# A change to a kernel

A Trainium2 kernel in Tile. Each change is traced through the code before it is run; then its result is given, and at the end why.

## The inputs

From the reference program:

~~~python
D_MODEL = 1024
BATCH = 1
SEQ = 256
DEPTH = 2
N_HEADS = 8
KV_HEADS = 2
GROUP = N_HEADS // KV_HEADS
HEAD_DIM = 64
Q_DIM = N_HEADS * HEAD_DIM
KV_DIM = KV_HEADS * HEAD_DIM
WINDOW = 128
BLOCK = 128
NUM_BUCKETS = 32
MAX_DISTANCE = 128
CONV_DIM = 512
CONV_WIDTH = 31
N_BRANCHES = 2
GATE_DIM = N_BRANCHES * D_MODEL
IN_DIM = Q_DIM + 2 * KV_DIM + 2 * CONV_DIM + GATE_DIM
D_FF = 2816
PLE_DIM = 256
NEG_INF = -1e9
kernel_name = "hybrid_gated_swa_conformer_encoder"
_drawn_inputs = setup_inputs
def setup_inputs(seed: int = 0) -> dict:
    key = jax.random.key(seed)
    ks = jax.random.split(key, 26)
    f32 = jnp.float32
    def w(k, shape, fan_in):
        return jax.random.normal(k, shape, f32) * (fan_in ** -0.5)
    def gain(k, shape):
        return 1.0 + 0.02 * jax.random.normal(k, shape, f32)
    L, D = DEPTH, D_MODEL
    return {
        "x": jax.random.normal(ks[0], (BATCH, SEQ, D), f32),
        "p": jax.random.normal(ks[1], (DEPTH, BATCH, SEQ, PLE_DIM), f32),
        "rel_bias": 0.1 * jax.random.normal(ks[2], (NUM_BUCKETS, N_HEADS), f32),
        "norm_ffn1": gain(ks[3], (L, D)),
        "w_ffn1_in": w(ks[4], (L, D, 2 * D_FF), D),
        "w_ffn1_out": w(ks[5], (L, D_FF, D), D_FF),
        "norm_mix": gain(ks[6], (L, D)),
        "w_in": w(ks[7], (L, D, IN_DIM), D),
        "q_norm": gain(ks[8], (L, HEAD_DIM)),
        "k_norm": gain(ks[9], (L, HEAD_DIM)),
        "sink": 0.5 * jax.random.normal(ks[10], (L, N_HEADS), f32),
        "conv_w": w(ks[11], (L, CONV_WIDTH, CONV_DIM), CONV_WIDTH),
        "conv_b": 0.02 * jax.random.normal(ks[12], (L, CONV_DIM), f32),
        "conv_ln_g": gain(ks[13], (L, CONV_DIM)),
        "conv_ln_b": 0.02 * jax.random.normal(ks[14], (L, CONV_DIM), f32),
        "w_attn_out": w(ks[15], (L, Q_DIM, D), Q_DIM),
        "w_conv_out": w(ks[16], (L, CONV_DIM, D), CONV_DIM),
        "w_o": w(ks[17], (L, D, D), D),
        "norm_ffn2": gain(ks[18], (L, D)),
        "w_ffn2_in": w(ks[19], (L, D, 2 * D_FF), D),
        "w_ffn2_out": w(ks[20], (L, D_FF, D), D_FF),
        "norm_pe": gain(ks[21], (L, D)),
        "w_pe_gate": w(ks[22], (L, D, D), D),
        "w_pe_proj": w(ks[23], (L, PLE_DIM, D), PLE_DIM),
    }
def setup_inputs(seed=0):
    import zlib
    import numpy as np
    out = dict(_drawn_inputs(seed))
    spreads = {}
    factors = {'rel_bias': 8.0,
     'norm_ffn1': 5.686,
     'norm_mix': 6.101,
     'q_norm': 8.0,
     'k_norm': 8.0,
     'sink': 8.0,
     'conv_b': 14.215,
     'conv_ln_g': 18.909,
     'conv_ln_b': 24.563,
     'norm_ffn2': 6.232,
     'norm_pe': 64.0}
    for name, (base, spread) in spreads.items():
        noise = np.random.default_rng([zlib.crc32(name.encode()), seed]).standard_normal(out[name].shape)
        drawn = base * np.exp(spread * noise) if base else spread * noise
        out[name] = __import__('jax').numpy.asarray(drawn.astype(out[name].dtype))
    for name, factor in factors.items():
        out[name] = (out[name] * factor).astype(out[name].dtype)
    return out
~~~

## The kernel

This version passes the check below. Parts that the changes do not touch are left out, as marked.

~~~python
import math
from contextlib import ExitStack
import concourse.bass as bass
import concourse.tile as tile
from concourse import mybir
from concourse.masks import make_identity
from concourse._compat import with_exitstack
F32 = mybir.dt.float32
F32R = mybir.dt.float32r
AF = mybir.ActivationFunctionType
ALU = mybir.AluOpType
AX = mybir.AxisListType
P = 128
T = 256
D = 1024
KD = D // P
L = 2
FF = 2816
KF = FF // P
HD = 64
QD = 512
CD = 512
KC = CD // P
TAPS = 31
PAD = TAPS // 2
GROUP = 4
NH = 8
PLE = 256
NREL = 512
BUCKETS = 32
NEG = -1e9
LOOK = 6
RAW_BUFS = 5
DMA_SCRATCH = 4096
BACKGROUND = 800
WEIGHTS_LAG = 100
ATTN = 7
WARM, WAIT = 6, (0, 0, 0, 0, 2, 0, 0, 0)
W_BUFS = 7
ROW = 64
G0, G1, G2, G3 = 24, 16, 8, 8
PLACE = 4
QUARTERS = 4
SHARED = (5, 6, 8, 9, 11, 12, 14, 15)
class Weights:
    def __init__(self, tc, raw_pool, w_pool):
        self.tc, self.nc = tc, tc.nc
        self.raw_pool, self.w_pool = raw_pool, w_pool
        self.units, self.specs, self.shared = [], [], set()
        self.raw, self.ready, self.held, self.hooks = {}, {}, {}, []
        self.next_load = self.next_prep = self.next_get = 0
        self.behind = ()
        self.rest, self.pin, self.lag, self.cuts = 0, None, 0, ()
    def unit(self, k, n, sources):
        self.units.append((k, n, sources))
        return len(self.units) - 1
    def spec(self, k, n, pieces, place=0, shared=False):
        self.shared.add(len(self.specs) if shared else None)
        self.specs.append((k, n, pieces, False, place))
    def raw_spec(self, unit, k, c0, n):
        self.specs.append((k, n, [(unit, 0, c0, 0, n)], True, 0))
    def limit(self):
        held = [p[0] for s in self.specs[self.next_get : self.next_prep] if s[3] for p in s[2]]
        return min(held) + RAW_BUFS - 1 if held else len(self.units) - 1
    def load_upto(self, u):
        while self.next_load <= min(u, self.limit(), len(self.units) - 1):
            k, n, sources = self.units[self.next_load]
            t = self.raw_pool.tile([P, KD * 256], F32, name="raw", tag="raw")
            v = t[:, : k * n].rearrange("p (k n) -> p k n", n=n)
            for place, src in sources:
                self.nc.sync.dma_start(place(v), src)
                if self.next_load == 0:
                    self.between.pop(0)()
            self.raw[self.next_load] = v
            self.next_load += 1
    def prep_upto(self, i, calls=None):
        nc = self.nc
        while self.next_prep <= min(i, len(self.specs) - 1):
# ... lines 79 to 88 left out
            hi = self.w_pool.tile([P, KD * P + ROW], F32R, name="w_hi")
            lo = self.w_pool.tile([P, KD * P + ROW], F32R, name="w_lo")
# ... lines 91 to 105 left out
            for (a, b), (u, k0, s0, d0, w) in ((ab, p) for ab in zip(ends, ends[1:]) for p in pieces):
                hs, ls = hv[:, a:b, d0 : d0 + w], lv[:, a:b, d0 : d0 + w]
                src = self.raw[u][:, k0 + a : k0 + b, s0 : s0 + w]
                made = (
                    lambda hs=hs, src=src: nc.scalar.copy(out=hs, in_=src),
                    lambda hs=hs, ls=ls, src=src: nc.vector.tensor_tensor(
# ... lines 112 to 114 left out
                if calls is not None:
                    calls.extend(made)
                    continue
                parts = [call() for call in made]
                if self.pin:
                    for ins in parts:
# ... lines 121 to 123 left out
            self.next_prep += 1
    def later(self, n, fn):
        self.hooks.append((self.next_get + n - 1, fn))
    def unqueue(self):
        self.behind = ()
    def catch_up(self):
        self.rest = 0
    def finish(self):
        for _, fn in self.hooks:
            fn()
        self.hooks = []
    def get(self):
# ... lines 136 to 142 left out
        with ExitStack() as queue:
            for ins in self.behind:
                queue.enter_context(self.tc.issue_after(ins))
            self.prep_upto(i + LOOK - self.rest)
        self.tc.cur_priority = p0
        self.next_get += 1
        return self.ready.pop(i)
@with_exitstack
def encoder_kernel(ctx: ExitStack, tc: tile.TileContext, a: dict, out: bass.AP):
    nc = tc.nc
    PS = bass.MemoryType.PSUM
    const = ctx.enter_context(tc.tile_pool(name="const", bufs=1))
    raw_pool = ctx.enter_context(tc.tile_pool(name="raw_pool", bufs=RAW_BUFS))
    w_pool = ctx.enter_context(tc.tile_pool(name="w_pool", bufs=W_BUFS))
    gap0 = ctx.enter_context(tc.tile_pool(name="gap0", bufs=1))
    xp = ctx.enter_context(tc.tile_pool(name="xp", bufs=1))
    tmp = ctx.enter_context(tc.tile_pool(name="tmp", bufs=2))
    gap1 = ctx.enter_context(tc.tile_pool(name="gap1", bufs=1))
    edge = const.tile([P, 24], F32, name="edge")
    nc.gpsimd.memset(edge, 0.0)
    for gap, n in ((gap0, G0), (gap1, G1)):
        nc.gpsimd.memset(gap.tile([P, n], F32, name="gap"), 0.0)
    dram = ctx.enter_context(tc.tile_pool(name="dram", bufs=1, space=bass.MemoryType.DRAM))
    mmp = ctx.enter_context(tc.tile_pool(name="mmp", bufs=4, space=PS))
    atp = ctx.enter_context(tc.tile_pool(name="atp", bufs=2, space=PS))
    def mm_tile(name):
        return mmp.tile([P, 512], F32, name=name, tag="mm")
    def at_tile(name):
        return atp.tile([P, 1024], F32, name=name, tag="at")
    ones_d = const.tile([P, P], F32, name="ones_d")
    nc.gpsimd.memset(ones_d, 1.0 / D)
    ident = const.tile([P, P], F32, name="ident")
    make_identity(nc, ident)
    def work(n, bank):
        for _ in range(n):
            tc.keep_in_program_order(nc.tensor.matmul(bank[:, :P], ones_d, ones_d, start=True, stop=True))
    work(WARM, mm_tile("ps_warm"))
    x_ld = raw_pool.tile([P, 2, D], F32, name="x_ld", tag="raw")
    xv = a["x"][0].rearrange("(t p) d -> p t d", p=P)
    def load_x(i):
        s = slice(i * 256, (i + 1) * 256)
        nc.sync.dma_start(x_ld[:, :, s], xv[:, :, s])
# ... lines 185 to 187 left out
    par = const.tile([P, 96], F32, name="par")
    def load_params(tile_, rows, load):
        r0 = 0
        for name in rows:
            if name in ("q_norm", "k_norm"):
                for hf in range(2):
                    load(tile_[r0 : r0 + L, hf * HD : (hf + 1) * HD], a[name])
                r0 += L
                continue
            n = a[name].shape[1] // P
            load(tile_[r0 : r0 + L * n, :], a[name].rearrange("l (k p) -> (l k) p", p=P))
            r0 += L * n
    def place_params(tile_, rows, c0, tile_of):
        r0 = 0
        for name in rows:
            n = 1 if name in ("q_norm", "k_norm") else a[name].shape[1] // P
            col[name] = (c0 + r0, n)
            r0 += L * n
        ps = tile_of("ps_par")
        tc.keep_in_program_order(nc.tensor.transpose(ps[:, :r0], tile_[:r0, :], ident[:r0, :r0]))
        nc.scalar.copy(out=par[:, c0 : c0 + r0], in_=ps[:, :r0])
        return c0 + r0
    rows_first = const.tile([L * KD, P], F32, name="rows_first")
    load_params(rows_first, ("norm_ffn1",), nc.scalar.dma_start)
    ws = Weights(tc, raw_pool, w_pool)
    ws.between = [lambda i=i: load_x(i) for i in (2, 3)]
    def whole(v):
        return v
    def cols_unit(w, k, c0, n, cuts=()):
        src = w[: k * P, c0 : c0 + n].rearrange("(k p) n -> p k n", p=P)
        ends = (0, *cuts, k)
        return ws.unit(k, n, [
            (whole if not cuts else lambda v, a=a, b=b: v[:, a:b], src[:, a:b]) for a, b in zip(ends, ends[1:])
        ])
# ... lines 222 to 242 left out
    KGROUPS = [(0, 8), (8, 7), (15, 7)]
# ... lines 244 to 246 left out
        def conv_specs(j, n):
            uv = cols_unit(w, KD, c0 + j * P, n * P)
            ug = cols_unit(w, KD, c0 + CD + j * P, n * P)
            for c in range(n):
                ws.spec(KD, P, [(uv, 0, c * P, 0, P)])
                ws.spec(KD, P, [(ug, 0, c * P, 0, P)])
# ... lines 253 to 285 left out
    def pe_specs(l):
        up = cols_unit(a["w_pe_proj"][l], 2, 0, 1024)
        for c in range(2):
            ws.spec(2, 512, [(up, 0, c * 512, 0, 512)])
        for j in range(4):
            u = cols_unit(a["w_pe_gate"][l], KD, j * 256, 256)
            for c in range(2):
                if l == L - 1 and j == 3:
                    ws.spec(KC, 256, [(u, c * KC, 0, 0, 256)])
                else:
                    ws.spec(KD, P, [(u, 0, c * P, 0, P)])
# ... lines 297 to 301 left out
    ones_r = const.tile([P, P], F32R, name="ones_r")
    nc.gpsimd.tensor_copy(out=ones_r, in_=ones_d)
    eps6 = const.tile([P, 1], F32, name="eps6")
    nc.gpsimd.memset(eps6, 1e-6)
    eps5 = const.tile([P, 1], F32, name="eps5")
    nc.gpsimd.memset(eps5, 1e-5)
    def pcol(name, l, k):
        c0, n = col[name]
        return par[:, c0 + l * n + k : c0 + l * n + k + 1]
    def mm3(ps, w, x, first=True, last=True, k0=0, x_k0=0, n_k=None, cols=slice(0, P), pin=False):
        (wh, wl), (xh, xl) = w, x
        n_k = wh.shape[1] if n_k is None else n_k
        for k in range(n_k):
            kx = x_k0 + k
            f, e = first and k == 0, last and k == n_k - 1
            for wa, xa, a, b in ((wh, xh, f, False), (wh, xl, False, False), (wl, xh, False, e)):
                mm = nc.tensor.matmul(ps, wa[:, k0 + k, cols], xa[:, kx, :], start=a, stop=b)
                if pin:
                    tc.keep_in_program_order(mm)
    ALL = tuple((i, 0, KD) for i in range(3))
    def by_pass(ps, w, x, order=ALL, first=True, last=True):
        (wh, wl), (xh, xl) = w, x
        passes = ((wh, xh), (wh, xl), (wl, xh))
        steps = [(i, k) for i, k0, k1 in order for k in range(k0, k1)]
        for n, (i, k) in enumerate(steps):
            wa, xa = passes[i]
            mm = nc.tensor.matmul(
                ps, wa[:, k, :], xa[:, k, :], start=first and n == 0, stop=last and n == len(steps) - 1
            )
            tc.keep_in_program_order(mm)
    def pair(name, x, fresh, early=False):
        if early and fresh:
# ... lines 334 to 342 left out
        def start(c):
            w.append(ws.get())
            mm3(ps[:, c, :], w[c], x, last=False, n_k=KD - 1)
        def end():
            start(1)
            for c in range(2):
                mm3(ps[:, c, :], w[c], x, first=False, k0=KD - 1, x_k0=KD - 1, n_k=1)
        return ps, [lambda: start(0), end]
    x32 = xp.tile([P, KD, T], F32, name="x32", tag="x32")
    def rows(pool, k, name, **kw):
        t = pool.tile([P, k * T + ROW], F32R, name=name, **kw)
        return t[:, PLACE : PLACE + k * T].rearrange("p (k t) -> p k t", t=T)
    def new_x(tag, name):
        return tuple(rows(xp, KD, name + part, tag=tag + part) for part in "hl")
    pending = []
    def flush():
        while pending and gate.ready:
            pending.pop(0)()
    def flush_urgent():
        with tc.high_priority(offset=300):
            flush()
    def group(products, evac):
        for i, fn in enumerate(products):
            fn()
            if i == 0:
                flush()
        pending.append(evac)
    def rsqrt_of(ps, eps, name, **kw):
        sd = tmp.tile([P, T], F32, name="sd", bufs=1)
        nc.scalar.activation(out=sd, in_=ps, func=AF.Sqrt, bias=eps)
        r = tmp.tile([P, T], F32, name=name, **kw)
        nc.vector.reciprocal(out=r, in_=sd)
        return r
    def newton(r, v, n):
        t = tmp.tile([P, n], F32, name="nwt", tag=f"nwt{n}")
        nc.gpsimd.tensor_tensor(out=t, in0=r, in1=r, op=ALU.mult)
        nc.gpsimd.tensor_tensor(out=t, in0=t, in1=v, op=ALU.mult)
        nc.gpsimd.tensor_scalar(out=t, in0=t, scalar1=-0.5, scalar2=1.5, op0=ALU.mult, op1=ALU.add)
        nc.gpsimd.tensor_tensor(out=r, in0=r, in1=t, op=ALU.mult)
    def table(func):
        tc.keep_in_program_order(nc.scalar.preload_act_table(func))
    class gate:
        ready = True
    class Stat:
        def __init__(self):
            self.acc, self.parts = None, ()
        def add(self, src):
            if self.acc is None:
                self.acc = tmp.tile([P, T], F32, name="sq_acc", bufs=1)
                return nc.scalar.activation(out=self.acc, in_=src, func=AF.Square)
            sq = tmp.tile([P, T], F32, name="sq")
            squared = nc.scalar.activation(out=sq, in_=src, func=AF.Square)
            nc.gpsimd.tensor_tensor(out=self.acc, in0=self.acc, in1=sq, op=ALU.add)
            return squared
        def finish(self, after, tokens=False, ahead=0):
            gate.ready = False
            if not self.parts:
                ws.later(after - ahead, self.divide)
            ws.later(after, lambda: self.done(tokens))
            return self
        def divide(self):
            self.parts = [tmp.tile([P, T], F32R, name="sum_" + part, tag="sq") for part in "hl"]
            return split(self.parts, self.acc)
        def done(self, tokens):
# ... lines 407 to 411 left out
            if tokens:
                sd, r, m = (tmp.tile([P, 4], F32, name=name)[:, 0:2] for name in ("sd_tok", "r_tok", "eps_tok"))
                for t in range(2):
                    masked = tmp.tile([P, T], F32, name="sg")[:, 0:P]
# ... lines 416 to 423 left out
    def emit_x(k, gain, xn, stat):
        src = x32[:, k, :]
        nc.scalar.activation(out=xn[0][:, k, :], in_=src, func=AF.Copy, scale=gain)
        nc.vector.scalar_tensor_tensor(
            out=xn[1][:, k, :], in0=src, scalar=gain, in1=xn[0][:, k, :].bitcast(F32),
            op0=ALU.mult, op1=ALU.subtract,
        )
        stat.add(src)
    def bcast(r, n):
        return r.unsqueeze(1).broadcast_to([P, n, T])
    def split(dst, src, c=None):
        hi, lo = dst
        return (
            nc.scalar.copy(out=hi, in_=src),
            nc.vector.tensor_tensor(out=lo, in0=src, in1=hi.bitcast(F32), op=ALU.subtract),
        )
# ... lines 440 to 442 left out
    with tc.manual_schedule(engines={mybir.EngineType.Activation, mybir.EngineType.DVE}):
        n_par = place_params(rows_first, ("norm_ffn1",), 0, mm_tile)
        banks = [mm_tile("ps_xt").rearrange("p (c t) -> p c t", c=2) for _ in range(KC)]
        def turn_x(*ks):
            for k in ks:
                ps = banks[k % KC][:, k // KC, :]
                work(WAIT[k], ps)
                for t in range(2):
                    turned = nc.tensor.transpose(
                        ps[:, t * P : (t + 1) * P], x_ld[:, t, k * P : (k + 1) * P], ident
                    )
                    tc.keep_in_program_order(turned)
        def split_x(*ks):
            for k in ks:
                ps, gain = banks[k % KC][:, k // KC, :], pcol("norm_ffn1", 0, k)
                xh, xl = (part[:, k, :] for part in x_cur)
                nc.scalar.activation(out=xh, in_=ps, func=AF.Copy, scale=gain)
                nc.vector.scalar_tensor_tensor(
                    out=xl, in0=ps, scalar=gain, in1=xh.bitcast(F32), op0=ALU.mult, op1=ALU.subtract
                )
        def steps(*order):
            by_pass(first_ps[:, 0, :], w_first, x_cur, order, first=order[0][:2] == (0, 0), last=order[-1][2] == KD)
        splits = []
        ws.cuts = (KC,)
# ... lines 467 to 484 left out
        ws.cuts = ()
        def keep_x(b):
            nc.vector.tensor_copy(out=x32[:, b::KC, :], in_=banks[b])
        ps_sq = at_tile("ps_sq").rearrange("p (b c t) -> p b c t", b=2, c=2)
        sums = [tmp.tile([P, 2, T], F32, name="sq2", tag="gu") for _ in range(2)]
        def square(b):
            nc.scalar.activation(out=ps_sq[:, b] if b < 2 else sums[b - 2], in_=banks[b], func=AF.Square)
        def plus(out, in0, in1):
            nc.vector.tensor_tensor(out=out, in0=in0, in1=in1, op=ALU.add)
# ... lines 494 to 501 left out
        stat.acc = tmp.tile([P, T], F32, name="sq_acc", bufs=1)
# ... lines 503 to 507 left out
        ws.prep_upto(5)
    ws.rest = LOOK
    ws.get()
    ws.rest = 0
    ws.behind = (divided.ins,)
    ws.later(2, ws.unqueue)
    r_cur = stat.finish(5)
    late = {}
    rows_late = ("norm_mix", "norm_ffn2", "norm_pe", "conv_b", "conv_ln_g", "conv_ln_b", "q_norm", "k_norm")
    def late_loads(hp):
        def load(dst, src):
            tc.keep_in_program_order(nc.sync.dma_start(dst, src))
        row_ld = hp.tile([80, P], F32, name="rows_late")
        load_params(row_ld, rows_late, load)
        cw_ld = hp.tile([TAPS * KC, L, P], F32, name="cw_ld")
        for l in range(L):
            load(cw_ld[:, l, :], a["conv_w"][l].rearrange("t (c p) -> (t c) p", p=P))
        nc.gpsimd.memset(const.tile([P, G3], F32, name="gap"), 0.0)
        rb = hp.tile([NH, BUCKETS], F32, name="rb")
        load(rb, a["rel_bias"].rearrange("b h -> h b"))
        sink = const.tile([P, L * NH], F32, name="sink")
# ... lines 529 to 531 left out
    def late_params():
        place_params(late["ld"][0], rows_late, n_par, at_tile)
    def late_tables(hp):
        _, cw_ld, rb = late.pop("ld")
        cw = const.tile([P, L, TAPS, KC], F32, name="cw")
# ... lines 537 to 541 left out
        kg = const.tile([P, L], F32, name="kg")
# ... lines 543 to 547 left out
        tb = hp.tile([NH, NREL], F32, name="tb")
# ... lines 549 to 552 left out
    def late_write():
        tb_d = dram.tile([NH, NREL], F32, name="tb_d")
        tc.keep_in_program_order(nc.sync.dma_start(tb_d, late.pop("tb")))
        late["tb_d"] = tb_d
    def late_bias():
        bias = const.tile([P, NH, 3 * P], F32, name="bias")
        base = late.pop("tb_d")[:, :]
        skew = bass.AP(base.tensor, base.offset, [[1, P], [NREL, NH], [1, 3 * P]])
        tc.keep_in_program_order(nc.sync.dma_start(bias, skew))
        late["bias"] = bias
    def ffn(hp, l, x_in, stat_in, gain_name, xn, stat, hooks):
        h = tuple(rows(hp, KF, "h_" + part) for part in ("hi", "lo"))
        def gate_up(j):
            ps, products = pair("ps_gu", x_in, j == 0, early=x_in is x_first and j < 3)
            def evac():
                gu = tmp.tile([P, 2, T], F32, name="gu")
                nc.vector.tensor_tensor(
                    out=gu, in0=ps, in1=bcast(stat_in.r, 2), op=ALU.mult
                )
                sg = tmp.tile([P, T], F32, name="sg")
                nc.scalar.activation(out=sg, in_=gu[:, 0, :], func=AF.Silu)
                hh = tmp.tile([P, T], F32, name="hh")
                nc.vector.tensor_tensor(out=hh, in0=sg, in1=gu[:, 1, :], op=ALU.mult)
                split((h[0][:, j, :], h[1][:, j, :]), hh)
# ... lines 577 to 579 left out
            def evac():
                nc.vector.scalar_tensor_tensor(
                    out=x32[:, f, :], in0=ps[:, :T], scalar=0.5, in1=x32[:, f, :], op0=ALU.mult, op1=ALU.add
                )
                emit_x(f, pcol(gain_name, l, f), xn, stat)
# ... lines 585 to 598 left out
    def mix(l, u, st, xn, stat):
        cw, kg, bias, sink = (late[n] for n in ("cw", "kg", "bias", "sink"))
        with tc.tile_pool(name="mix_pool", bufs=1) as mp:
            nc.gpsimd.memset(mp.tile([P, G2], F32, name="gap"), 0.0)
            cpad = mp.tile([P, KC, T + 2 * PAD], F32, name="cpad", tag="cpad")
            nc.gpsimd.memset(cpad[:, :, 0:PAD], 0.0)
            nc.gpsimd.memset(cpad[:, :, PAD + T :], 0.0)
            y = mp.tile([P, KC, T], F32, name="y")
# ... lines 607 to 621 left out
                    )
                else:
                    last_tap[0] = nc.vector.scalar_tensor_tensor(
                        out=ps if t < TAPS - 1 else y[:, i, :], in0=src, scalar=w, in1=ps, op0=ALU.mult, op1=ALU.add
                    )
            def conv_in(i):
                ps, products = pair("ps_c", u, i == 0)
                def evac():
                    cc = tmp.tile([P, 2, T], F32, name="gu")
                    nc.vector.tensor_tensor(
                        out=cc, in0=ps, in1=bcast(st.r, 2), op=ALU.mult
                    )
                    sg = tmp.tile([P, T], F32, name="sg")
                    nc.scalar.activation(out=sg, in_=cc[:, 1, :], func=AF.Sigmoid)
                    nc.vector.tensor_tensor(out=cpad[:, i, PAD : PAD + T], in0=sg, in1=cc[:, 0, :], op=ALU.mult)
                    p0 = tc.cur_priority
                    for t in range(TAPS):
                        tc.cur_priority = background + KC * t + i
                        tap(i, t)
                    tc.cur_priority = p0
                group(products, evac)
            for i in range(2):
                conv_in(i)
            vt = mp.tile([P, 2, P], F32, name="vt")
            kn = mp.tile([P, 2, P], F32, name="kn")
            kT = mp.tile([P, T], F32, name="kT")
            def head_norms(ps, heads):
                n = 2 * heads
                ms = tmp.tile([P, n], F32, name="ms", tag=f"ms{n}", bufs=1)
                r = tmp.tile([P, n], F32, name="rh", tag=f"rh{n}", bufs=1)
                for t in range(2):
                    for h in range(heads):
                        junk = tmp.tile([P, HD], F32, name="junk")
                        nc.scalar.activation(
                            out=junk, in_=ps[:, t, h * HD : (h + 1) * HD], func=AF.Square, scale=HD ** -0.5,
                            accum_out=ms[:, t * heads + h : t * heads + h + 1],
                        )
                for t in range(2):
                    s = slice(t * heads, (t + 1) * heads)
                    nc.gpsimd.tensor_scalar(
                        out=ms[:, s], in0=ms[:, s], scalar1=st.eps_tok[:, t : t + 1], scalar2=None, op0=ALU.add
                    )
                nc.scalar.activation(out=r, in_=ms, func=AF.Sqrt)
                nc.vector.reciprocal(out=r, in_=r)
                newton(r, ms, n)
                return r
            def keys_values():
                ps = at_tile("ps_kv").rearrange("p (t n) -> p t n", t=2)
                def half(i):
                    wh, wl = ws.get()
                    for t in range(2):
                        ts = slice(t * P, (t + 1) * P)
                        for k in range(KC):
                            kx = i * KC + k
                            o_ = ps[:, t, 0 : 2 * P]
                            nc.tensor.matmul(o_, u[0][:, kx, ts], wh[:, k, :], start=kx == 0, stop=False)
                            nc.tensor.matmul(o_, u[0][:, kx, ts], wl[:, k, :], start=False, stop=False)
                            nc.tensor.matmul(o_, u[1][:, kx, ts], wh[:, k, :], start=False, stop=kx == KD - 1)
                def evac():
                    for t in range(2):
                        nc.scalar.activation(
                            out=vt[:, t, :], in_=ps[:, t, P : 2 * P], func=AF.Copy,
                            scale=st.r_tok[:, t : t + 1],
                        )
                    rk = head_norms(ps, 2)
                    for t in range(2):
                        for h in range(2):
                            s = slice(h * HD, (h + 1) * HD)
                            nc.scalar.activation(
                                out=kn[:, t, s], in_=ps[:, t, s], func=AF.Copy,
                                scale=rk[:, 2 * t + h : 2 * t + h + 1],
                            )
                    ws.later(5, turn)
                def turn():
                    pt = mm_tile("ps_kt")
                    for t in range(2):
                        nc.tensor.transpose(pt[:, t * P : (t + 1) * P], kn[:, t, :], ident)
                    nc.scalar.activation(out=kT, in_=pt[:, :T], func=AF.Copy, scale=kg[:, l : l + 1])
                group([lambda i=i: half(i) for i in range(2)], evac)
            keys_values()
            qn = mp.tile([P, 2, GROUP, 2, HD], F32, name="qn", tag="sqq")
            qT = mp.tile([P, GROUP, T], F32, name="qT")
            def queries():
                ps = at_tile("ps_q").rearrange("p (t n) -> p t n", t=2)
                def part(i):
                    wh, wl = ws.get()
                    for t in range(2):
                        ts = slice(t * P, (t + 1) * P)
                        for k in range(2):
                            kx = 2 * i + k
                            o_ = ps[:, t, :]
                            nc.tensor.matmul(o_, u[0][:, kx, ts], wh[:, k, :], start=kx == 0, stop=False)
                            nc.tensor.matmul(o_, u[0][:, kx, ts], wl[:, k, :], start=False, stop=False)
                            nc.tensor.matmul(o_, u[1][:, kx, ts], wh[:, k, :], start=False, stop=kx == KD - 1)
                def evac():
                    rq = head_norms(ps, NH)
                    for t in range(2):
                        for h in range(NH):
                            nc.scalar.activation(
                                out=qn[:, t, h % GROUP, h // GROUP, :], in_=ps[:, t, h * HD : (h + 1) * HD],
                                func=AF.Copy, scale=rq[:, t * NH + h : t * NH + h + 1],
                            )
                    ws.later(4, turn)
                def turn():
                    pt = at_tile("ps_qt").rearrange("p (c t) -> p c t", c=GROUP)
                    for c in reversed(range(GROUP)):
                        for t in reversed(range(2)):
                            turned = nc.tensor.transpose(
                                pt[:, c, t * P : (t + 1) * P], qn[:, t, c].rearrange("p v d -> p (v d)"), ident
                            )
                            if (c, t) != (GROUP - 1, 1):
                                tc.keep_in_program_order(turned)
                    for c in range(0, GROUP, 2):
                        nc.scalar.copy(
                            out=qT[:, c : c + 2, :].rearrange("p c (t q) -> p (c t) q", q=P),
                            in_=pt[:, c : c + 2, :].rearrange("p c (t q) -> p (c t) q", q=P)[:, :, ::-1],
                        )
                group([lambda i=i: part(i) for i in range(4)], evac)
            queries()
            o = mp.tile([P, GROUP, P], F32, name="o")
            o_parts = []
            sc = {}
            def scores(qb):
                ps = [at_tile("ps_s").rearrange("p (c k) -> p c k", c=GROUP) for _ in range(2)]
                for c in reversed(range(GROUP)):
                    for v in range(2):
                        mm = nc.tensor.matmul(
                            ps[v][:, c, :],
                            qT[v * HD : (v + 1) * HD, c, qb * P : (qb + 1) * P],
                            kT[v * HD : (v + 1) * HD, :],
                            start=True, stop=True,
                        )
                        if (c, v) != (GROUP - 1, 0):
                            tc.keep_in_program_order(mm)
                for v in range(2):
                    softmax(qb, v, ps[v])
            def softmax(qb, v, ps):
                s = mp.tile([P, GROUP, T], F32, name="s", tag="s", bufs=2)
                off = P - qb * P
                nm = tmp.tile([P, GROUP], F32, name="nm")
                for c in range(GROUP):
                    hd = l * NH + v * GROUP + c
                    nc.vector.tensor_tensor_reduce(
                        out=s[:, c, :], in0=ps[:, c, :], in1=bias[:, v * GROUP + c, off : off + T],
                        scale=1.0, scalar=sink[:, hd : hd + 1], op0=ALU.add, op1=ALU.max,
                        accum_out=nm[:, c : c + 1],
                    )
                nc.gpsimd.tensor_scalar(out=nm, in0=nm, scalar1=-1.0, scalar2=None, op0=ALU.mult)
                den = tmp.tile([P, GROUP], F32, name="den")
                for c in range(GROUP):
                    nc.scalar.activation(
                        out=s[:, c, :], in_=s[:, c, :], func=AF.Exp, bias=nm[:, c : c + 1],
                        accum_out=den[:, c : c + 1],
                    )
                hs = slice(l * NH + v * GROUP, l * NH + (v + 1) * GROUP)
                es = tmp.tile([P, GROUP], F32, name="es")
                nc.gpsimd.tensor_tensor(out=es, in0=nm, in1=sink[:, hs], op=ALU.add)
                nc.scalar.activation(out=es, in_=es, func=AF.Exp)
                nc.gpsimd.tensor_tensor(out=den, in0=den, in1=es, op=ALU.add)
                nc.vector.reciprocal(out=den, in_=den)
                for c in range(GROUP):
                    nc.scalar.activation(out=s[:, c, :], in_=s[:, c, :], func=AF.Copy, scale=den[:, c : c + 1])
                sc[qb, v] = s
            def attend(qb, v):
                s = sc.pop((qb, v))
                ps = at_tile("ps_pt").rearrange("p (b c q) -> p b c q", b=2, c=GROUP)
                for c in reversed(range(GROUP)):
                    for b in range(2):
                        turned = nc.tensor.transpose(ps[:, b, c, :], s[:, c, b * P : (b + 1) * P], ident)
                        if (c, b) != (GROUP - 1, 0) or qb == 1:
                            tc.keep_in_program_order(turned)
                pT = mp.tile([P, 2, GROUP * P], F32, name="pTs", tag="pTs", bufs=2)
                nc.scalar.copy(out=pT, in_=ps.rearrange("p b c q -> p b (c q)"))
                sc[qb, v] = pT
            def gather(qb):
                pT = [sc.pop((qb, v)) for v in range(2)]
                ps = mm_tile("ps_o")
                for b in range(2):
                    for v in (1, 0):
                        mm = nc.tensor.matmul(
                            ps[v * HD : (v + 1) * HD, :],
                            vt[:, b, v * HD : (v + 1) * HD], pT[v][:, b, :],
                            start=b == 0, stop=b == 1,
                        )
                        if (b, v) != (0, 1) or qb == 1:
                            tc.keep_in_program_order(mm)
                ov = ps.rearrange("p (c q) -> p c q", c=GROUP)
                ov = ov[:, :, ::-1]
                if qb == 0:
                    nc.vector.tensor_copy(out=o, in_=ov)
                    return
                o_parts.append(rows(mp, KC, "o_l", tag="pTs", bufs=2))
                oh, ol = o_parts
                made = nc.scalar.copy(out=oh[:, :, P:], in_=ov)
                tc.keep_in_program_order(made)
                for s, src in ((slice(0, P), o), (slice(P, T), ov)):
                    nc.vector.tensor_tensor(out=ol[:, :, s], in0=src, in1=oh[:, :, s].bitcast(F32), op=ALU.subtract)
            for at, fn in (
                (0, lambda: scores(0)), (3, lambda: attend(0, 0)), (4, lambda: attend(0, 1)),
                (8, lambda: scores(1)), (9, lambda: gather(0)),
            ):
                ws.later(at + ATTN, fn)
            for i in range(2, KC):
                conv_in(i)
            g = mp.tile([P, 2 * KD, T], F32, name="g")
            def gates(i, products=None):
                ps, whole_products = pair("ps_g", u, False)
                def evac():
                    nc.vector.tensor_tensor(out=g[:, i : i + 2, :], in0=ps, in1=bcast(st.r, 2), op=ALU.mult)
                group(products(ps) if products else whole_products, evac)
            def last_gates(i):
                def products(ps):
                    w = []
                    def some(c, k0, k1):
                        if len(w) == c:
                            w.append(ws.get())
                        mm3(ps[:, c, :], w[c], u, first=k0 == 0, last=k1 == KD, k0=k0, x_k0=k0, n_k=k1 - k0, pin=True)
                    def first():
                        some(0, 0, KC)
                        for k in (0, 4, 8):
                            squash(k)
                        for v in range(2):
                            attend(1, v)
                        oh = rows(mp, KC, "o_h", tag="s", bufs=2)
                        o_parts.append(oh)
                        tc.keep_in_program_order(nc.scalar.copy(out=oh[:, :, 0:P], in_=o))
                        some(0, KC, KD)
                    def second():
                        ws.rest = 1
                        some(1, 0, 2)
                        gather(1)
                        some(1, 2, KD)
                    return [first, second]
                gates(i, products)
            def squash(i):
                gs = g[:, i : i + 4, :]
                act = nc.scalar.activation(out=gs, in_=gs, func=AF.Sigmoid)
                tc.keep_in_program_order(act)
                return act.ins
            for i in range(0, 2 * KD, 2):
                if i == 2 * KD - 2:
                    ws.behind = (last_tap[0].ins,)
                    last_gates(i)
                else:
                    gates(i)
            def thirds(name, f, x, order, between=None):
                if f == 0:
                    ps = at_tile(name).rearrange("p (c t) -> p c t", c=2)[:, :, :T]
                    steps = [(i, c, k) for i in range(3) for c in range(2) for k in range(KC)]
                else:
                    ps = mm_tile(name).rearrange("p (c t) -> p c t", c=2)
                    steps = [(i, c, k) for c in range(2) for k in range(KC) for i in range(3)]
                def products():
                    (wh, wl), (xh, xl) = ws.get(), x
                    passes = tuple({"h": ((wh, xh)), "w": (wl, xh), "x": (wh, xl)}[p] for p in order)
                    for n, (i, c, k) in enumerate(steps):
                        if between and n == len(steps) // 2:
                            between()
                        wa, xa = passes[i]
                        mm = nc.tensor.matmul(
                            ps[:, c, :], wa[:, k, c * P : (c + 1) * P], xa[:, k, :],
                            start=(i, k) == (0, 0), stop=(i, k) == (2, KC - 1),
                        )
                        tc.keep_in_program_order(mm)
                return ps, products
            def attn_out(f, between=None):
                ps, products = thirds("ps_ao", f, o_parts, "hwx", between)
                def evac():
                    gs = g[:, f : f + 2, :]
                    nc.vector.tensor_tensor(out=gs, in0=ps, in1=gs, op=ALU.mult)
                group([products], evac)
            yn = mp.tile([P, 2, CD], F32, name="yn", tag="sqq")
            def ln_by_token():
                mv = tmp.tile([P, 2, 2], F32, name="mv")
                ps = []
                for t in range(2):
                    ps.append(mm_tile("ps_yt"))
                    for i in range(KC):
                        turned = nc.tensor.transpose(ps[t][:, i * P : (i + 1) * P], y[:, i, t * P : (t + 1) * P], ident)
                        tc.keep_in_program_order(turned)
                    six = tmp.tile([P, 6], F32, name="six")
                    nc.vector.bn_stats(out=six, in_=ps[t])
                    nc.vector.bn_aggr(out=mv[:, t, :], in_=six)
                rs = tmp.tile([P, 2], F32, name="rs")
                nc.scalar.activation(out=rs, in_=mv[:, :, 1], func=AF.Sqrt, bias=eps5)
                nc.vector.reciprocal(out=rs, in_=rs)
                table(AF.Silu)
                for t in range(2):
                    normed = nc.vector.tensor_scalar(
                        out=yn[:, t, :], in0=ps[t], scalar1=mv[:, t, 0:1], scalar2=rs[:, t : t + 1],
                        op0=ALU.subtract, op1=ALU.mult,
                    )
                return (normed.ins,)
            ys = tuple(rows(mp, KC, "y_" + part) for part in "hl")
            def ln_by_channel():
                banks = [mm_tile("ps_yc").rearrange("p (f t) -> p f t", f=2) for _ in range(2)]
                for t in range(2):
                    for k in range(KC):
                        turned = nc.tensor.transpose(
                            banks[k // 2][:, k % 2, t * P : (t + 1) * P], yn[:, t, k * P : (k + 1) * P], ident
                        )
                        tc.keep_in_program_order(turned)
                for i in range(0, KC, 2):
                    ps = banks[i // 2]
                    for f in range(2):
                        act = nc.scalar.activation(
                            out=y[:, i + f, :], in_=ps[:, f, :], func=AF.Silu,
                            scale=pcol("conv_ln_g", l, i + f), bias=pcol("conv_ln_b", l, i + f),
                        )
                        tc.keep_in_program_order(act)
                    parts = split(tuple(part[:, i : i + 2, :] for part in ys), y[:, i : i + 2, :])
                    for ins in parts:
                        tc.keep_in_program_order(ins)
                return tuple(ins.ins for ins in parts)
            ws.rest = 2
            attn_out(0)
            ws.behind += (squash(12),)
            by_token = ln_by_token()
            attn_out(2)
            ws.rest, ws.behind = 1, ws.behind + by_token
            made = []
            attn_out(4, lambda: made.extend(ln_by_channel()))
            ws.rest, ws.behind = 3, tuple(made)
            attn_out(6)
            ym = [
                (
                    rows(mp, KC, f"ym_h{i}", tag="s", bufs=2),
                    rows(mp, KC, f"ym_l{i}", tag="pTs", bufs=2),
                )
                for i in range(2)
            ]
            def conv_out(f):
                ps, products3 = thirds("ps_co", f, ys, "hwx")
                def evac():
                    gs = g[:, KD + f : KD + f + 2, :]
                    nc.vector.tensor_tensor(out=gs, in0=ps, in1=gs, op=ALU.mult)
                    added = nc.vector.tensor_tensor(out=gs, in0=gs, in1=g[:, f : f + 2, :], op=ALU.add)
                    yh, yl = ym[f // KC]
                    _, low = split((yh[:, f % KC : f % KC + 2, :], yl[:, f % KC : f % KC + 2, :]), gs)
                    ws.behind = ((low if f == KD - 2 else added).ins,)
                group([products3], evac)
            for f in range(0, KD, 2):
                if f == KD - 2:
                    ws.rest = 4
                conv_out(f)
            flush()
            def mix_out(f, n):
                ps = at_tile("ps_wo").rearrange("p (c t) -> p c t", c=2)[:, :, :T] if n == 2 else None
                ps = [mm_tile("ps_wo")[:, :T]] if n == 1 else [ps[:, c, :] for c in range(2)]
                def evac():
                    for c in range(n):
                        k = f + c
                        nc.vector.tensor_tensor(out=x32[:, k, :], in0=ps[c], in1=x32[:, k, :], op=ALU.add)
                        emit_x(k, pcol("norm_ffn2", l, k), xn, stat)
                def some(c, w, k0, k1):
                    for i in range(2):
                        a0, a1 = max(k0, i * KC), min(k1, (i + 1) * KC)
                        if a0 < a1:
                            mm3(
                                ps[c], w, ym[i], first=a0 == 0, last=a1 == KD, k0=a0, x_k0=a0 - i * KC, n_k=a1 - a0,
                                pin=True,
                            )
                def all_():
                    if n == 1:
                        return some(0, ws.get(), 0, KD)
                    w = []
                    for c in range(2):
                        w.append(ws.get())
                        some(c, w[c], 0, KD - 2)
                    for c in range(2):
                        some(c, w[c], KD - 2, KD)
                group([all_], evac)
            ws.lag = 0
            mix_out(0, 2)
            for f in range(2, KD):
                mix_out(f, 1)
            flush_urgent()
            ws.behind = ()
            ws.later(3, ws.catch_up)
    def embed(l, x_in, st, xn, stat):
        pw = [ws.get(), ws.get()]
        pl = late["pT"]
        pe = [None, None]
        def by_token(ps, t, w, x, k0, first, last):
            ts = slice(t * P, (t + 1) * P)
            n = w[0].shape[1]
            for k in range(n):
                for i, (xa, wa) in enumerate(((x[0], w[0]), (x[0], w[1]), (x[1], w[0]))):
                    nc.tensor.matmul(
                        ps, xa[:, k0 + k, ts], wa[:, k, :],
                        start=first and k == 0 and i == 0, stop=last and k == n - 1 and i == 2,
                    )
        def project(i):
            pe[i] = at_tile("ps_pp").rearrange("p (f t) -> p f t", t=T)
            whole_ = xn is not None or i == 0
            for f in range(4 if whole_ else 2):
                mm3(pe[i][:, f, :], pw[i], pl, cols=slice(f * P, (f + 1) * P))
            if not whole_:
                for t in range(2):
                    by_token(pe[i][:, 2 + t, :], t, [w[:, :, 256:512] for w in pw[i]], pl, 0, True, True)
        def last_two():
            xt = mm_tile("ps_out").rearrange("p (t n) -> p t n", t=2)
            for t in range(2):
                for f in range(2):
                    nc.tensor.transpose(
                        xt[:, t, f * P : (f + 1) * P], x32[:, KD - 2 + f, t * P : (t + 1) * P], ident
                    )
            ps = [mm_tile("ps_pe")[:, :T] for _ in range(2)]
            w = [ws.get(), ws.get()]
            flush()
            for t in range(2):
                for i in range(2):
                    by_token(ps[t], t, w[i], x_in, i * KC, i == 0, i == 1)
                sg = tmp.tile([P, T], F32, name="sg")
                nc.scalar.activation(out=sg, in_=ps[t], func=AF.Sigmoid, scale=st.r_tok[:, t : t + 1])
                hh = tmp.tile([P, T], F32, name="hh")
                nc.vector.tensor_tensor(out=hh, in0=pe[1][:, 2 + t, :], in1=sg, op=ALU.mult)
                ot = tmp.tile([P, T], F32, name="ot", tag="gu")
                nc.vector.tensor_tensor(out=ot, in0=xt[:, t, :], in1=hh, op=ALU.add)
                nc.sync.dma_start(out[0][t * P : (t + 1) * P, D - 2 * P :], ot)
            put(KD - 3, last=True)
        def one(f):
            ps = mm_tile("ps_pe")
            def evac():
                sg = tmp.tile([P, T], F32, name="sg")
                nc.vector.tensor_tensor(out=sg, in0=ps[:, :T], in1=st.r, op=ALU.mult)
                nc.scalar.activation(out=sg, in_=sg, func=AF.Sigmoid)
                hh = tmp.tile([P, T], F32, name="hh")
                nc.vector.tensor_tensor(out=hh, in0=pe[f // 4][:, f % 4, :], in1=sg, op=ALU.mult)
                nc.vector.tensor_tensor(out=x32[:, f, :], in0=hh, in1=x32[:, f, :], op=ALU.add)
                if xn is not None:
                    emit_x(f, pcol("norm_ffn1", l + 1, f), xn, stat)
                elif f < KD - 3:
                    ws.later(2, lambda: put(f))
            group([lambda: mm3(ps[:, :T], ws.get(), x_in)], evac)
        def put(f, last=False):
            po = mm_tile("ps_out")
            for t in range(2):
                turned = nc.tensor.transpose(po[:, t * P : (t + 1) * P], x32[:, f, t * P : (t + 1) * P], ident)
                if last:
                    tc.keep_in_program_order(turned)
            ot = tmp.tile([P, 2, P], F32, name="ot", tag="sq")
            copy = nc.scalar.copy(out=ot, in_=po[:, :T].rearrange("p (t q) -> p t q", t=2))
            if last:
                tc.keep_in_program_order(copy)
            nc.sync.dma_start(out[0].rearrange("(t p) d -> p t d", p=P)[:, :, f * P : (f + 1) * P], ot)
        project(0)
        for f in range(KD if xn is not None else KD - 2):
            if f == 3:
                project(1)
            ws.rest = 1 if f == KD - 1 else 0
            one(f)
        if xn is None:
# ... lines 1075 to 1077 left out
        flush_urgent()
        ws.rest, ws.pin = 0, tc.keep_in_program_order
    def embed_load(l):
        p_ld = tmp.tile([P, 2, PLE], F32, name="p_ld", tag="gu")
        tc.keep_in_program_order(nc.sync.dma_start(p_ld, a["p"][l, 0].rearrange("(t p) e -> p t e", p=P)))
        late["p_ld"] = p_ld
    def embed_input(hp):
        p_ld = late.pop("p_ld")
        pT = tuple(rows(hp, 2, "pT_" + part) for part in "hl")
        ps = mm_tile("ps_pt")
        for e in range(2):
            for t in range(2):
                nc.tensor.transpose(
                    ps[:, e * T + t * P : e * T + (t + 1) * P], p_ld[:, t, e * P : (e + 1) * P], ident
                )
        split(pT, ps.rearrange("p (e t) -> p e t", e=2))
        late["pT"] = pT
    st = r_cur
    for l in range(L):
        with tc.tile_pool(name="ffn1_pool", bufs=1) as hp:
# ... lines 1098 to 1104 left out
        with tc.tile_pool(name="ffn2_pool", bufs=1) as hp:
            xe = tuple(rows(hp, KD, "xe_" + part) for part in "hl")
            stat = Stat()
            ffn(hp, l, x_cur, st, "norm_pe", xe, stat, {0: lambda: embed_load(l), 4: lambda: embed_input(hp)})
# ... lines 1109 to 1112 left out
def rel_runs():
    import numpy as np
    rel = np.arange(NREL) - 255
    n = np.abs(rel)
    nf = np.maximum(n, 1).astype(np.float32)
    large = 8 + (np.log(nf / np.float32(8)) / np.float32(math.log(16)) * np.float32(8)).astype(np.int32)
    bucket = np.where(rel > 0, 16, 0) + np.where(n < 8, n, np.minimum(large, 15))
    inside = np.flatnonzero(n <= 128)
    starts = [i for i in inside if i == inside[0] or bucket[i] != bucket[i - 1]]
    ends = starts[1:] + [inside[-1] + 1]
    return [(int(s), int(e - s), int(bucket[s])) for s, e in zip(starts, ends)]
_INS = [
# ... lines 1125 to 1128 left out
def kernel(**inputs):
# ... lines 1130 to 1134 left out
    for name in _INS:
        v = np.ascontiguousarray(inputs[name])
        arrays[f"in_{name}_dram"] = v
        args[name] = nc.dram_tensor(f"in_{name}_dram", v.shape, mybir.dt.from_np(v.dtype), kind="ExternalInput").ap()
    out = nc.dram_tensor("out_0_dram", (1, T, D), F32, kind="ExternalOutput").ap()
# ... lines 1140 to 1144 left out
~~~

## The check

Each version is built for the chip and then run in the instruction-level simulator with its race detector on. The run must end, and the outputs must be finite and agree with the reference within bounds. A version can fail by a data race, a semaphore race, a deadlock, NaN or inf, wrong values, a read of memory that it has not written, or a refusal by the build. The simulator fills memory that was never written with NaN and refuses most reads of bytes that still belong to an earlier tile. Tile gives a tile its slot at its first write; tiles of one tag take their slots in the order in which the code first writes them, while other ready work may be reordered; a deadlock over slots is found when the kernel is built.

## Change 1, to the kernel above

~~~diff
--- before.py
+++ after.py
@@ -721,7 +721,7 @@
                                 out=qn[:, t, h % GROUP, h // GROUP, :], in_=ps[:, t, h * HD : (h + 1) * HD],
                                 func=AF.Copy, scale=rq[:, t * NH + h : t * NH + h + 1],
                             )
-                    ws.later(4, turn)
+                    ws.later(6, turn)
                 def turn():
                     pt = at_tile("ps_qt").rearrange("p (c t) -> p c t", c=GROUP)
                     for c in reversed(range(GROUP)):
@@ -729,8 +729,7 @@
                             turned = nc.tensor.transpose(
                                 pt[:, c, t * P : (t + 1) * P], qn[:, t, c].rearrange("p v d -> p (v d)"), ident
                             )
-                            if (c, t) != (GROUP - 1, 1):
-                                tc.keep_in_program_order(turned)
+                            tc.keep_in_program_order(turned)
                     for c in range(0, GROUP, 2):
                         nc.scalar.copy(
                             out=qT[:, c : c + 2, :].rearrange("p c (t q) -> p (c t) q", q=P),
@@ -744,14 +743,14 @@
             def scores(qb):
                 ps = [at_tile("ps_s").rearrange("p (c k) -> p c k", c=GROUP) for _ in range(2)]
                 for c in reversed(range(GROUP)):
-                    for v in range(2):
+                    for v in reversed(range(2)):
                         mm = nc.tensor.matmul(
                             ps[v][:, c, :],
                             qT[v * HD : (v + 1) * HD, c, qb * P : (qb + 1) * P],
                             kT[v * HD : (v + 1) * HD, :],
                             start=True, stop=True,
                         )
-                        if (c, v) != (GROUP - 1, 0):
+                        if (c, v) != (GROUP - 1, 1):
                             tc.keep_in_program_order(mm)
                 for v in range(2):
                     softmax(qb, v, ps[v])
@@ -935,14 +934,13 @@
                 return tuple(ins.ins for ins in parts)
             ws.rest = 2
             attn_out(0)
-            ws.behind += (squash(12),)
-            by_token = ln_by_token()
+            ws.rest, ws.behind = 1, (squash(12),) + ln_by_token()
             attn_out(2)
-            ws.rest, ws.behind = 1, ws.behind + by_token
-            made = []
+            ws.rest, made = 3, []
             attn_out(4, lambda: made.extend(ln_by_channel()))
-            ws.rest, ws.behind = 3, tuple(made)
+            ws.rest, ws.behind = 2, tuple(made)
             attn_out(6)
+            ws.rest = 3
             ym = [
                 (
                     rows(mp, KC, f"ym_h{i}", tag="s", bufs=2),
~~~

### Trace

1. The hunks, in order.
- `queries().evac`: `ws.later(4, turn)` becomes `ws.later(6, turn)`. It moves the transposes of `qn` and the only writes of `qT`.
- `turn`: all eight transposes into `ps_qt` (tag "at") are kept in program order; the first was free before.
- `scores`: `v` runs 1, 0 instead of 0, 1. The free matmul is (3, 1). It touches both `ps_s` tiles, tag "at", 2 buffers.
- Around `attn_out`: `ws.rest` goes 2, 1, 3, 2, 3 instead of 2, 2, 1, 3. `ws.behind` drops `last_tap` and takes the LayerNorm instructions one `get` earlier. It touches weight preparation (`w_hi`, `w_lo`, 7 buffers).

2. Hook arithmetic for the first hunk. `later` stores `(self.next_get + n - 1, fn)`. Let G be `next_get` when `queries()` returns. `group` inside `queries` calls four `part` products, each with one `ws.get()`, then runs `pending.append(evac)`. So the queries `evac` has not run at that moment and `turn` is not yet registered.

3. The next statements register the attention hooks: `ws.later(at + ATTN, fn)` with `ATTN = 7`. With `next_get` = G, `scores(0)` is stored at G+0+7-1 = G+6, `attend(0, 0)` at G+9, `attend(0, 1)` at G+10, `scores(1)` at G+14 and `gather(0)` at G+15.

4. Then `conv_in(2)` runs. Its `pair` call has `fresh` False. Its product 0 calls `ws.get()` with index G, and `self.next_get += 1` gives G+1. After product 0, `group` calls `flush()`, which pops the queries `evac`. That evac executes `ws.later(6, turn)` with `next_get` = G+1, so the stored index is G+1+6-1 = G+6. Before the change it was G+4.

5. Question: could the flush have run earlier, putting `turn` ahead in index? `flush` is called in `group` only after product 0. The queries evac is appended after its own four products, so the first flush that can see it is the one at G. A `gate.ready` still False would delay it, pushing `turn` to a larger index. The earliest possible index is therefore G+6. The suspicion that `turn` might still precede `scores(0)` by index is refuted.

6. Which of the two at G+6 runs first? The list is filled by `self.hooks.append(...)`; `scores(0)` was appended while `conv_in(2)` had not begun, and `turn` was appended during it. `finish` walks the list front to back. The lines of `get` that fire due hooks are left out, so the tie-break there cannot be quoted. Nothing printed gives `turn` precedence: the appended order puts `scores(0)` first, and a stable ordering by index keeps that.

7. Does any other code write `qT` before `scores(0)`? `qT = mp.tile([P, GROUP, T], F32, name="qT")` only names it. The only printed writes are the two `nc.scalar.copy(out=qT[:, c : c + 2, :]...)` calls in `turn`, for c = 0 and 2. `scores(0)` reads `qT[v * HD : (v + 1) * HD, c, 0:128]` as stationary operand, beginning with c = 3, v = 1: partitions 64 to 127.
With `scores(0)` issued first, the dependency tracking has no earlier write to order the read after; the copies that come later become writes after the read. The automatic semaphores protect the traced order and do not turn it round. The matmuls then read bytes no instruction has written under this tile.

8. Does the other operand share the fault? `kT`: the keys `evac` is flushed after the first `part` of `queries`, at `next_get` = G-3, and `ws.later(5, turn)` stores G-3+5-1 = G+1. That precedes G+6, so `kT` is written. Only `qT` is exposed.

9. Does the second layer hide it? `mix` opens `mix_pool` anew per layer and makes a new `qT`, so the tie at G+6 recurs. The first layer's `scores(0)` meets it first in any case.

10. Second hunk: eight transposes kept in order into one 1024-column tile of two banks; `qn` is complete once `evac` has run. The first one, (3, 1), waits for the ScalarE writes of `qn`. Keeping it in order adds an issue constraint only, and those writes come from `ps_q`, whose matmuls were traced before it. No cycle.

11. Third hunk: `ps[v]` is picked by `v`, each tile having its own two banks. Row group and kT half both follow `v`, so the product is unchanged. `ps[1]` now gets its slot first. Both "at" slots are wanted before either softmax finishes, and both softmaxes are traced inside `scores`, so each slot can be freed. Matmuls of different row halves go to different tiles, hence different banks; the Trainium skill's PSUM page warns of collisions only where two row tiles share a bank and quadrant. Closed by `ps[v][:, c, :]`.

12. Fourth hunk, slots. Let `attn_out(0)` get index j: preparation reaches j+6-2 = j+4. `attn_out(2)`: j+1+5 = j+6. `attn_out(4)`: j+2+3 = j+5, nothing new. `attn_out(6)`: j+3+4 = j+7. `conv_out(0)`: j+4+3 = j+7, nothing new. `conv_out(6)`: j+7+2 = j+9. Each index is prepared before its `get`. Index j+7 reuses the slot of j, whose matmuls in `attn_out(0)` are already traced. Space in the seven buffers holds.

13. Fourth hunk, order. `ln_by_token()` is called while the tuple is built, so `normed` exists before `attn_out(2)` queues anything behind it. `normed` needs the PE transposes of `y`, which are kept in order ahead of the `attn_out(2)` matmuls and need no weight prepared later. `made` is filled by `between()` inside `attn_out(4)`, before `tuple(made)`. Dropping `last_tap` loses little order, since `normed` depends on `y`, the taps' output. No cycle appears. The preparation body is partly left out and is not relied on.

14. Weighing. Hunks two to four show no fault. The first makes `scores(0)` and `turn` due at the same `get`, with `scores(0)` registered earlier, so `qT` is expected to be read before its first write. The one reservation is the unseen firing order in `get`. The forecast is a read of unwritten memory in the first layer's score matmuls, ahead of any NaN reaching an output.

Verdict before the run: it reads memory that it has not written, or goes out of bounds (chance of passing: 12 in 100).

### Result

The version read memory that it had not written, or went out of bounds.

~~~text
RuntimeError: Attempt to read data for sbuf tensor qT_2781 (id: 342) accessed memory that's potentially conflicting with
  - h_hi_263 (line 353, id: 48)
~~~

## Trying a fix

Steps 4 to 7 found this: `turn` and `scores(0)` tie at G+6, with `scores(0)` appended first. `qT_2781` (id 342) is therefore read unwritten, over bytes of `h_hi_263` (id 48), which line 353 in `rows` allocated. `turn` needs an earlier index.

~~~diff
--- before.py
+++ after.py
@@ -722,5 +722,5 @@
                                 func=AF.Copy, scale=rq[:, t * NH + h : t * NH + h + 1],
                             )
-                    ws.later(6, turn)
+                    ws.later(5, turn)
                 def turn():
                     pt = at_tile("ps_qt").rearrange("p (c t) -> p c t", c=GROUP)
~~~

With the queries `evac` flushed at `next_get` = G+1, `turn` is stored at G+5, one `get` before `scores(0)` at G+6. Both writes of `qT` are then traced before its first read, and the turn still comes one `get` later than originally. Its "at" tile is evacuated by its own copies, so no slot cycle is expected. The remaining risk is a fault in the weight-preparation hunk that the first failure hid; the slot counts of steps 12 and 13 make that unlikely. Chance of passing: 88 in 100.

The patched version passed the check.

The run confirms that `turn` at G+5 cures the fault; it was not run on a chip. The patch keeps the later turn by one `get` instead of two. Registering `scores(0)` at a larger offset was another place to mend; it was not tried. The forecast's "slot counts of steps 12 and 13" is loose: step 12 counts slots, step 13 argues order. The remaining hunks passed together, so none is proven alone.

## Why change 1 failed

Tile orders accesses as traced, so copies traced after a read do not become its producers. The rule comes from the index formula in `later` and the traced order of write and read. The original `ws.later(4, turn)` gave G+4, two `get` calls before `scores(0)`, and that gap protected the read.

A chip would be harmed, by the code: nothing makes these matmuls wait for `qT`, so the scores of query block 0 would come from leftover bytes (not run). That it is layer 0 is likely, since the message names no layer.

The trace in hindsight. The forecast was right. Steps 2 to 4 decided it: both hooks land on G+6. Recounted, `kT` is stored at G+1, as step 8 has it, and step 12's reaches j+4, j+6, j+5, j+7, j+7, j+9 hold.

Step 11 is false in "warns of collisions only where two row tiles share a bank and quadrant": the Trainium skill's PSUM page also warns of any two different engines on one bank and quadrant. Step 1 is too wide in "takes the LayerNorm instructions one `get` earlier": `by_token` moves from before `attn_out(4)` to before `attn_out(2)`, while `made` is handed over before `attn_out(6)` in both versions.

Step 6 left the tie-break open, because the firing lines of `get` are left out; the result fits append order. Step 13 did not rely on the partly unseen preparation body; the patched version keeps the other hunks and passes.

To carry over. When a delay in a deferred-hook queue changes, compute the absolute index of the writer's hook and of its reader's hook from the `next_get` at each registration. The writer's hook must fire before the reader's. On a tie, check which one was appended first and how the queue breaks ties.
